# A change to a kernel

A Trainium2 kernel in raw Bass. Each change is traced through the code before it is run; then its result is given, and at the end why.

## The inputs

From the reference program:

~~~python
D_MODEL = 1024
BATCH = 1
SEQ = 512
DEPTH = 2
N_EVEN = (DEPTH + 1) // 2
N_ODD = DEPTH // 2
GDN_HEAD_DIM = 128
GDN_WIDTH = D_MODEL // 2
GDN_HEADS = GDN_WIDTH // GDN_HEAD_DIM
CONV_K = 4
CHUNK = 64
S5_WIDTH = D_MODEL - GDN_WIDTH
S5_GROUP = 16
S5_GROUPS = S5_WIDTH // S5_GROUP
S5_STATE = 64
SB_HEAD_DIM = 128
SB_HEADS = D_MODEL // SB_HEAD_DIM
QBLOCK = 128
FFN_HIDDEN = -(-8 * D_MODEL // (3 * 256)) * 256
EVEN_IN = 4 * GDN_WIDTH + 2 * GDN_HEADS + S5_WIDTH
NORM_EPS = 1e-6
kernel_name = "hybrid_gdn_s5_stickbreak_adaln"
~~~

The reference program's inputs, by name, type and shape:

~~~text
x: float32 [1, 512, 1024]
c: float32 [1, 1024]
ada_w: float32 [2, 1024, 6144]
ada_b: float32 [2, 6144]
norm_mix_w: float32 [2, 1024]
norm_ffn_w: float32 [2, 1024]
ffn_w_in: float32 [2, 1024, 5632]
ffn_w_out: float32 [2, 2816, 1024]
hy_w_in: float32 [1, 1024, 2568]
hy_conv_w: float32 [1, 4, 1536]
hy_a_log: float32 [1, 4]
hy_dt_bias: float32 [1, 4]
hy_head_norm_w: float32 [1, 128]
s5_lam_re: float32 [1, 32, 64]
s5_lam_im: float32 [1, 32, 64]
s5_log_dt: float32 [1, 32]
s5_b_re: float32 [1, 32, 64, 16]
s5_b_im: float32 [1, 32, 64, 16]
s5_c_re: float32 [1, 32, 16, 64]
s5_c_im: float32 [1, 32, 16, 64]
s5_d: float32 [1, 512]
s5_glu_w: float32 [1, 512, 512]
s5_glu_b: float32 [1, 512]
hy_w_out: float32 [1, 1024, 1024]
sb_w_in: float32 [1, 1024, 3072]
sb_w_out: float32 [1, 1024, 1024]
final_norm_w: float32 [1024]
~~~

## The kernel

This version passes the check below. Parts that the changes do not touch are left out, as marked.

~~~python
from contextlib import ExitStack
import numpy as np
import concourse.bass as bass
from concourse import mybir
F32 = mybir.dt.float32
F32R = mybir.dt.float32r
I32 = mybir.dt.int32
ALU = mybir.AluOpType
ACT = mybir.ActivationFunctionType
AX = mybir.AxisListType
P = 128
T = 512
D = 1024
KT = D // P
TT = T // P
# ... lines 16 to 20 left out
G, GH, GP = 32, 16, 64
PAIRS = G // 2
SC = 8
# ... lines 24 to 26 left out
B_U, B_QKV, B_Z, B_GLU, B_OUT0, B_FF0 = 0, 4, 16, 20, 24, 32
FF_UNITS = 2 * (HALVES[0] + HALVES[1]) + 2 * 16
B_SB = B_FF0 + FF_UNITS
# ... lines 30 to 50 left out
def trunk(nc, x, c, ada_w, ada_b, norm_mix_w, norm_ffn_w, ffn_w_in, ffn_w_out, hy_w_in, hy_conv_w,
# ... lines 52 to 55 left out
    with ctx:
        base = -(-nc.sbuf_base // 64) * 64
        def at(name, offset, shape, dt=F32):
            return nc.alloc_sbuf_tensor_at(name, shape, dt, offset=base + round(offset * KB))
        h = at("h", 0, [P, KT, T])
        raw = [at(f"raw{s}", 16 + 8 * s, [P, 2048]) for s in range(2)]
        whi = [at(f"whi{s}", 32 + 8 * s, [P, 2048], F32R) for s in range(2)]
        wlo = [at(f"wlo{s}", 48 + 8 * s, [P, 2048], F32R) for s in range(2)]
        hn_hi = at("hn_hi", 64, [P, KT, T], F32R)
        hn_lo = at("hn_lo", 80, [P, KT, T], F32R)
# ... lines 66 to 68 left out
        ada1_acc = at("ada1_acc", 168, [P, 3072])
        x_tok = at("x_tok", 64, [P, TT, D])
        x_sq = at("x_sq", 154, [P, TT, D])
# ... lines 72 to 78 stand in the diff
        bb_re, bb_im = (at(n, 117 + i, [P, PAIRS, GH]) for i, n in enumerate(("bb_re", "bb_im")))
        w_ba = at("w_ba", 119, [P, KT, 8])
        w_ba_hi, w_ba_lo = at("w_ba_hi", 119.25, [P, KT, 8], F32R), at("w_ba_lo", 119.5, [P, KT, 8], F32R)
        u_perm = at("u_perm", 96, [P, 4, SC, NC])
        v_re = at("v_re", 120, [P, PAIRS, SC + 1, GH])
        v_im = at("v_im", 129, [P, PAIRS, SC + 1, GH])
        m_in = at("m_in", 138, [P, G, P])
        u_rows = at("u_rows", 154, [P, G, NC])
        m_pair, u_pair = (t[:, :, :].rearrange("p (i two) m -> p i two m", two=2) for t in (m_in, u_rows))
        wt_re = at("wt_re", 178, [P, PAIRS, SC, GH])
# ... lines 89 to 95 stand in the diff
                        for i, n in enumerate(("pw_re", "pw_im")))
        f_co = at("f_co", 177.375, [P, 2, PAIRS])
        y_s5 = at("y_s5", 162, [P, 4, SC, NC])
# ... lines 99 to 127 left out
        ident, ones, triu, tril, below = (small(n, [P, P])
# ... lines 129 to 131 left out
        tmp = [small(f"tmp{i}", [P, T]) for i in range(2)]
        S = at("S", 194.5, [P, NH, P])
# ... lines 134 to 137 left out
        vec_a, vec_b = at("vec_a", 174.0, [96, P]), at("vec_b", 174.5, [93, P])
        ba_row = at("ba_row", 136, [8, T])
        vb = small("vb", [P, 93])
        ada_bias = small("ada_bias", [P, 96])
        mod = small("mod", [P, 96])
        c_col, c_act = small("c_col", [P, 8]), small("c_act", [P, 8])
        n_scale = small("n_scale", [P, KT])
        cst = small("cst", [P, 2])
        ss, rstd = small("ss", [P, TT]), small("rstd", [P, TT])
        ba = small("ba", [P, TT, 8])
# ... lines 148 to 155 left out
        lam = at("lam", 184, [P, 12, PAIRS])
        q_pw = at("q_pw", 200.5, [P, 2, SC, PAIRS])
        g_tq = at("g_tq", 176.0, [P, 4, PAIRS])
        bb_t = at("bb_t", 175.0, [P, PAIRS, GH])
        both_re, both_im = at("both_re", 112, [P, PAIRS, 48]), at("both_im", 115, [P, PAIRS, 48])
# ... lines 161 to 167 stand in the diff
        flat = banks[:, :, :].rearrange("p b t -> p (b t)")
        u_dram = nc.dram_tensor("u_rows_dram", [SC, W, NC], F32, kind="Internal").ap()
        y_dram = nc.dram_tensor("y_rows_dram", [SC, W, NC], F32, kind="Internal").ap()
        def sem(name):
            return ctx.enter_context(nc.semaphore(name))
        raw_in = [sem(f"raw{s}_loaded") for s in range(2)]
        hi_done, lo_done = sem("weights_hi_done"), sem("weights_lo_done")
        block_done, block_free = sem("block_done"), sem("block_free")
        x_in, vec_in, c_in, lam_in, bc_in, gdn_in = (sem(n) for n in (
# ... lines 177 to 179 left out
        vec_t, vec_ready, c_ready = sem("vectors_turned"), sem("vectors_ready"), sem("c_ready")
        x_t, x_done = sem("x_turned"), sem("x_copied")
        xn_tok, xn_t, xn_done = sem("x_normed"), sem("x_normed_turned"), sem("x_normed_copied")
        ada0_ld = [sem(f"ada0_loaded{s}") for s in range(2)]
        first_ld = [sem(f"ada_first{g}_loaded") for g in range(8)]
        ba_rows, ba_copied = sem("ba_rows_summed"), sem("ba_rows_copied")
        ada1_ld = [sem(f"ada1_loaded{s}") for s in range(2)]
        both_done = sem("both_groups_ready")
        sq_zero, shift_sum = sem("square_sums_zeroed"), sem("shift_columns_summed")
        ada_used, mod_sum, mod_done = sem("ada_tiles_used"), sem("mod_summed"), sem("mod_ready")
        sq_done, sq_added, ss_done = sem("squares_ready"), sem("squares_added"), sem("mean_square_ready")
        sd_done, diag_done, rb_done = sem("norm_root_ready"), sem("norm_diag_ready"), sem("norm_rows_ready")
        h_scaled, hi_norm, hn_done = sem("h_scaled"), sem("hn_hi_done"), sem("hn_done")
        dve_step, act_step, pool_step = sem("dve_steps"), sem("act_steps"), sem("pool_steps")
        dt_done, lam_exp, lam_trig = (sem(n) for n in ("dt_ready", "lambda_angles", "lambda_trig"))
        lam_t, pw_done, c_t, c_done, bb_done, v_done, wt_done, wt_t_done, w_done = (sem(n) for n in (
            "powers_turned", "powers_ready", "c_turned", "c_ready_s5", "b_bar_ready", "v_ready",
            "w_rows_ready", "w_turned", "w_ready"))
        m_zero, k_sum, k_done, m_done = (sem(n) for n in (
            "m_zeroed", "taps_summed", "taps_ready", "m_ready"))
        u_out, u_in, p_sum, p_done, scan_done = (sem(n) for n in (
# ... lines 201 to 206 left out
        ba_in, ba_split, ba_sum = (sem(n) for n in (
# ... lines 208 to 232 left out
        g_abs, g_ln, beta_done, o_red, oz_done, glu_hi = (sem(n) for n in (
# ... lines 234 to 260 left out
        def _(sp):
            def load_slot(n, s, views, first=False):
                if not first:
                    sp.wait_ge(lo_done, n - 1)
                for dst, src in views:
                    sp.dma_start(dst, src).then_inc(raw_in[s], 16)
            def cols(wt, col, k=KT, width=256):
                def views(s):
                    half = k // 2
                    dst = raw[s][:, 0:k * width].rearrange("p (k m) -> p k m", k=k)
                    src = wt[:, bass.ds(col, width)].rearrange("(k p) m -> p k m", p=P)
                    return [(dst[:, 0:half, :], src[:, 0:half, :]), (dst[:, half:k, :], src[:, half:k, :])]
                return views
            def ada0_tile(part, t):
                n = 8 * part + t
                if n >= 18:
                    sp.wait_ge(ada_used, n - 1)
                src = ada_w[0].rearrange("(p t) n -> p t n", t=8)[:, t, part * D:(part + 1) * D]
                sp.dma_start(ada0_in[n % 2][:, :], src).then_inc(ada0_ld[n % 2], 16)
# ... lines 280 to 284 left out
            for g in range(8):
# ... lines 286 to 288 left out
                if g == 3:
                    load_slot(0, 0, cols(w, U0)(0), first=True)
            load_slot(1, 1, cols(w, U0 + 256)(1), first=True)
            for s in range(2):
                load_slot(2 + s, s, cols(w, 256 * s)(s))
            sp.wait_ge(hn_done, KT)
            sp.dma_start(skip[:, :, :].rearrange("p g h -> p (g h)"), s5_d.to_broadcast([GH, W]))\
              .then_inc(skip_in, 16)
            for t in range(4):
# ... lines 298 to 308 stand in the diff
                ada0_tile(2, t)
                if t % 4 == 3:
                    load_slot(8 + t // 4, t // 4, cols(w, 256 * (6 + t // 4))(t // 4))
            for t in range(2):
                ada0_tile(3, t)
            sp.wait_ge(k_done, 8)
            sp.wait_ge(skip_done, 1)
            for j in range(1, SC):
                sp.dma_start(m_in[j * GH:(j + 1) * GH, :, j * GH:P],
                             m_in[0:GH, :, 0:P - j * GH]).then_inc(m_done, 16)
# ... lines 319 to 325 left out
            for i in range(SC):
# ... lines 327 to 329 left out
                sp.dma_start(y_dram[i].rearrange("(g h) c -> h g c", h=GH),
                             u_rows[i * GH:(i + 1) * GH, :, :]).then_inc(y_out, 16)
# ... lines 332 to 338 left out
            def ffn(layer, slot):
                first = 0
                for half, n_f in enumerate(HALVES):
                    def in_slots(i):
                        for s in range(2):
                            sp.wait_ge(lo_done, slot + 2 * i + s - 1)
                            dst = raw[s][:, :].rearrange("p (k two m) -> p k two m", k=KT, two=2)
                            for two in range(2):
                                src = ffn_w_in[layer][:, bass.ds(two * F + (first + s) * P + i * 256, P)]
                                sp.dma_start(dst[:, :, two, :], src.rearrange("(k p) m -> p k m", p=P))\
                                  .then_inc(raw_in[s], 16)
# ... lines 350 to 382 left out
        def _(pe):
# ... lines 384 to 387 left out
            def gemm(b, s, j, rhs_hi, rhs_lo, k_tiles=KT, width=256, units=1, last_tile=None):
                mh = whi[s][:, 0:k_tiles * width].rearrange("p (k m) -> p k m", k=k_tiles)
                ml = wlo[s][:, 0:k_tiles * width].rearrange("p (k m) -> p k m", k=k_tiles)
                c0, c1 = j * P, (j + 1) * P
                for k in range(k_tiles):
                    if last_tile is not None and k == k_tiles - 1:
                        pe.wait_ge(block_free, last_tile)
                    last = pass3(bank[b][:, :], mh[:, k, c0:c1], ml[:, k, c0:c1],
                                 rhs_hi[:, k, :], rhs_lo[:, k, :], k == 0, k == k_tiles - 1)
                last.then_inc(block_done, units)
            def slot_ready(n):
                pe.wait_ge(lo_done, n + 1)
            def four_blocks(slot, unit, rhs_hi, rhs_lo, k_tiles=KT, first=False):
                for s in range(2):
                    slot_ready(slot + s)
                    for j in range(2):
                        r = 2 * s + j
                        if not first:
                            pe.wait_ge(block_free, unit + r - 3)
                        gemm(r, s, j, rhs_hi, rhs_lo, k_tiles)
# ... lines 408 to 420 left out
            def norm(n, mods=()):
# ... lines 422 to 432 left out
                if mods:
                    pe.wait_ge(ada_used, 64)
# ... lines 435 to 440 left out
                if mods:
                    last.then_inc(mod_sum, 1)
            def mod_parts(part, accs, n_used, b=7):
                for n, acc in enumerate(accs):
                    pe.wait_ge(ada_used, n_used[n])
# ... lines 446 to 449 left out
                last.then_inc(mod_sum, 1)
# ... lines 451 to 455 left out
            def shift_tile(t):
                pe.wait_ge(first_ld[t // 2], 16)
                if t == 0:
                    pe.wait_ge(c_ready, 1)
                    pe.wait_ge(sq_zero, 1)
                    pe.matmul(bank[4][:, 0:KT], ones[:, :], sq_sum[:, 0:KT], start=True, stop=False)
                for k in range(KT):
                    last = pe.matmul(bank[4][:, k:k + 1], ada_first[t // 4][:, t % 4, k * P:(k + 1) * P],
                                     c_act[:, t:t + 1], start=False, stop=t == 7 and k == KT - 1)
                if t == 7:
                    last.then_inc(shift_sum, 1)
            pe.wait_ge(x_in, 16 * TT)
            for k in range(KT):
                if k >= 4:
                    pe.wait_ge(x_done, k - 3)
                for t in range(TT):
                    last = pe.transpose(bank[k % 4][:, t * P:(t + 1) * P], x_tok[:, t, k * P:(k + 1) * P],
# ... lines 473 to 486 stand in the diff
                if k >= 4:
                    pe.wait_ge(xn_done, k - 3)
                for t in range(TT):
# ... lines 490 to 495 stand in the diff
            as_tiles_come(0, B_U, 0, (0, 1), lambda w_: w_[:, :].rearrange("p (k two m) -> p k two m", k=KT, two=2))
            pe.wait_ge(lam_exp, 1)
            pe.wait_ge(ba_split, 2)
            for k in range(KT):
                last = pass3(bank[5][0:8, :], w_ba_hi[:, k, :], w_ba_lo[:, k, :], hn_hi[:, k, :],
                             hn_lo[:, k, :], k == 0, k == KT - 1)
            last.then_inc(ba_rows, 1)
            slot_ready(1)
            for j in range(2):
                gemm(2 + j, 1, j, hn_hi, hn_lo)
            pe.wait_ge(c_raw_in, 16 * 4)
            for part, b in enumerate((4, 6)):
# ... lines 508 to 527 stand in the diff
            for part in range(2):
                for hb in range(2):
                    b = 4 + 2 * part + hb
                    for r in range(8):
                        for par in range(2):
                            i = 8 * hb + r
                            last = pe.matmul(bank[b][64 * par:64 * par + 64, r * NC:(r + 1) * NC],
                                             w_in[2 * part + hb][:, r, 64 * par:64 * par + 64],
                                             u_rows[:, 2 * i + par, :], start=True, stop=True)
                    last.then_inc(p_sum, 1)
            def squares_summed(w_, heads):
                for hd in heads:
                    pe.wait_ge(qk_sq, NH * w_ + hd + 1)
                    for c_ in range(TT):
                        last = pe.matmul(bank[6 - w_][:, TT * hd + c_:TT * hd + c_ + 1],
                                         tmp_o[hd % 2][:, c_ * P:(c_ + 1) * P], ones[:, 0:1],
                                         start=True, stop=True)
                    last.then_inc(qk_sum, 1)
            def ba_turned():
                pe.wait_ge(p_done, 4)
                pe.wait_ge(ba_copied, 1)
                for t in range(TT):
# ... lines 550 to 564 stand in the diff
                pe.wait_ge(g_abs, 1)
                pe.wait_ge(both_done, 1)
                pe.wait_ge(p_done, 4)
                pe.wait_ge(block_free, B_QKV + 6)
                for r in range(4):
                    for q, b in enumerate(TAP_BANKS):
                        pe.matmul(bank[b][0:48, r * P:(r + 1) * P], both_re[:, 4 * q + r, :],
                                  v_re[:, 4 * q + r, 0:SC, :], start=True, stop=False)
# ... lines 573 to 580 left out
                gl = g_log[:, :, :].rearrange("p c h -> p (c h)")
                pe.matmul(bank[7][:, 340:356], triu[:, :], gl, start=True, stop=True)
                pe.matmul(bank[7][:, 356:372], ones[:, :], gl, start=True, stop=True).then_inc(gc_sum, 1)
            def after_first():
                squares_summed(0, (2, 3))
                gate_sums()
            blocks_then(4, B_QKV + 4, {0: ba_turned, 2: lambda: squares_summed(0, (0, 1))})
            taps()
            pe.wait_ge(k_done, 2)
            blocks_then(6, B_QKV + 8, {0: after_first, 2: lambda: squares_summed(1, (0, 1))})
            pe.wait_ge(gc_diff, 1)
            blocks_then(8, B_Z, {0: lambda: squares_summed(1, (2, 3)),
                                 1: lambda: mod_parts(2, ada0_acc, (24, 32))})
# ... lines 594 to 606 left out
            pe.wait_ge(mod_done, 2)
# ... lines 608 to 621 left out
            pe.wait_ge(m_done, 16 * (SC - 1))
# ... lines 623 to 760 left out
            def ffn(layer, slot, unit, n):
                for half, n_f in enumerate(HALVES):
# ... lines 763 to 784 left out
                    slot, unit = slot + n_f, unit + 2 * n_f
# ... lines 786 to 804 left out
                    slot, unit = slot + 8, unit + 16
# ... lines 806 to 808 left out
            def project(p_, m):
                kind, j = m // 2, m % 2
                s, unit = (p_ + kind) % 2, B_SB + 6 * p_ + m
# ... lines 812 to 942 left out
        def _(act):
            count = [0]
            def step(ins):
                count[0] += 1
                ins.then_inc(act_step, 1)
                act.wait_ge(act_step, count[0])
# ... lines 949 to 959 left out
            act.dma_start(vec_a[:, :], ada_b.rearrange("l (k p) -> (l k) p", p=P)).then_inc(vec_in, 16)
            act.dma_start(vec_b[NMIX:NMIX + 16, :], norm_mix_w.rearrange("l (k p) -> (l k) p", p=P))\
               .then_inc(vec_in, 16)
            act.dma_start(vec_b[NFFN:NFFN + 16, :], norm_ffn_w.rearrange("l (k p) -> (l k) p", p=P))\
               .then_inc(vec_in, 16)
            act.wait_ge(lam_in, 48)
            act.activation(lam_raw[:, 2, :].rearrange("i (two p) -> i two p", two=2),
                           lam_raw[:, 3, 0:2].unsqueeze(2).to_broadcast([16, 2, GP]), ACT.Exp).then_inc(dt_done, 1)
            act.dma_start(vec_b[NFIN:NFIN + 8, :], final_norm_w.rearrange("(k p) -> k p", p=P))\
               .then_inc(vec_in, 16)
            act.dma_start(vec_b[GLUB:GLUB + 4, :], s5_glu_b[0].rearrange("(k p) -> k p", p=P))\
               .then_inc(vec_in, 16)
            act.dma_start(vec_b[HNW:HNW + 1, :], hy_head_norm_w).then_inc(vec_in, 16)
            act.dma_start(vec_b[CONV:CONV + 48, :], hy_conv_w[0].rearrange("j (b p) -> (j b) p", p=P))\
               .then_inc(vec_in, 16)
            act.wait_ge(c_in, 16)
            act.activation(c_act[:, :], c_col[:, :], ACT.Silu).then_inc(c_ready, 1)
            def c_parts():
                act.wait_ge(c_t, 1)
# ... lines 979 to 983 left out
                last.then_inc(c_done, 1)
# ... lines 985 to 988 left out
            act.wait_ge(consts, 1)
            act.wait_ge(ss_done, 1)
            act.activation(rstd[:, :], ss[:, :], ACT.Sqrt, bias=EPS_C, scale=1.0 / D).then_inc(sd_done, 1)
# ... lines 992 to 1008 stand in the diff
                act.wait_ge(raw_in[s], raw_value(n))
                if not first:
                    act.wait_ge(block_done, 2 * (n - 1))
                act.activation(whi[s][:, 0:width], raw[s][:, 0:width], ACT.Copy).then_inc(hi_done, 1)
            def hi_at(n0, i, per, s, width=2048):
                act.wait_ge(raw_in[s], 32 * (n0 // 2 + 1) + 16 * per * i)
                act.wait_ge(block_done, 2 * (n0 - 1) + 2 * per * i)
                act.activation(whi[s][:, 0:width], raw[s][:, 0:width], ACT.Copy).then_inc(hi_done, 1)
            def raw_value(n):
                return 32 * (n // 2 + 1)
            def norm_hi(n, shift, tiles=range(KT)):
                for k in tiles:
                    act.wait_ge(h_scaled, 8 * n + k + 1)
                    act.activation(hn_hi[:, k, :], tmp[k % 2][:, :], ACT.Identity,
                                   bias=mod[:, shift + k:shift + k + 1]).then_inc(hi_norm, 1)
# ... lines 1024 to 1026 left out
            def square(value, n, m, i=None):
                at_ = m if i is None else m + 4 * i
                act.wait_ge(block_free, value)
                act.wait_ge(sq_added, 8 * n + at_)
                act.activation(sq[:, :], h[:, at_, :], ACT.Square).then_inc(sq_done, 1)
            act.wait_ge(h_scaled, 1)
            for k in range(KT):
                act.activation(hn_hi[:, k, :], x_n[:, k, :], ACT.Identity, bias=mod[:, k:k + 1],
                               scale=n_scale[:, k:k + 1]).then_inc(hi_norm, 1)
            hi(1, 1, first=True)
            act.wait_ge(ba_rows, 1)
            act.activation(ba_row[:, :], bank[5][0:8, :], ACT.Copy).then_inc(ba_copied, 1)
            act.wait_ge(gdn_in, 32)
            act.activation(neg_a[:, :], neg_a[:, :], ACT.Exp).then_inc(neg_a_done, 1)
            for r in range(4):
                act.wait_ge(block_done, B_U + r + 1)
                act.activation(u_perm[:, r, :, :], perm(bank[r]), ACT.Copy).then_inc(block_free, 1)
# ... lines 1044 to 1053 left out
            def qkv(i):
                def tap(r):
                    act.wait_ge(block_done, B_QKV + 4 * i + r + 1)
                    if i == 0 and r == 0:
                        act.wait_ge(u_out, 64)
                    w3 = vb[:, CONV + 36 + r + 4 * i:CONV + 37 + r + 4 * i]
                    act.activation(conv[:, i, r, :], bank[r], ACT.Identity, scale=w3).then_inc(conv_tap, 1)
                def silu(r):
                    act.wait_ge(block_free, B_QKV + 4 * i + r + 1)
                    act.activation(conv[:, i, r, :], conv[:, i, r, :], ACT.Silu).then_inc(silu_done, 1)
                def squares_of_last(r):
                    if i > 0:
# ... lines 1066 to 1088 stand in the diff
                act.activation(dst[:, 8 * (q % 2):8 * (q % 2) + 8, :],
                               bank[4 + q].rearrange("p (i c) -> p i c", c=NC), ACT.Copy).then_inc(p_done, 1)
            qkv(1)
            act.wait_ge(g_abs, 1)
            step(act.activation(g_t[0][:, :, :], g_t[0][:, :, :], ACT.Exp, scale=-1.0))
            act.activation(g_t[0][:, :, :], g_t[0][:, :, :], ACT.Ln, bias=ONE_C).then_inc(g_ln, 1)
            act.activation(beta[:, :, :], ba[:, :, 0:NH], ACT.Sigmoid).then_inc(beta_done, 1)
            act.wait_ge(m_zero, 1)
            for q, b in enumerate(TAP_BANKS):
                act.wait_ge(k_sum, q + 1)
                for par in range(2):
                    rows = slice(32 * par, 32 * par + GH)
                    act.activation(m_pair[0:GH, 4 * q:4 * q + 4, par, :],
                                   bank[b][rows, :].rearrange("p (g m) -> p g m", g=4), ACT.Copy).then_inc(k_done, 1)
# ... lines 1103 to 1110 left out
            def drain(name, hd, dst, func=ACT.Copy):
# ... lines 1112 to 1115 left out
            def drain_scaled(name, hd, dst, scale):
# ... lines 1117 to 1129 left out
            for r in range(4):
                act.wait_ge(block_done, B_Z + 4)
                act.activation(z_act[:, r, :], bank[r], ACT.Silu).then_inc(block_free, 1)
# ... lines 1133 to 1183 left out
            def ffn(layer, slot, unit, n):
                act.preload_act_table(ACT.Silu)
                hidden = FT * layer
                for half, n_f in enumerate(HALVES):
# ... lines 1188 to 1196 left out
                    slot, unit, hidden = slot + n_f, unit + 2 * n_f, hidden + n_f
# ... lines 1198 to 1214 left out
                    slot, unit = slot + 8, unit + 16
# ... lines 1216 to 1307 left out
        def _(dve):
            count = [0]
            def step(ins):
                count[0] += 1
                ins.then_inc(dve_step, 1)
                dve.wait_ge(dve_step, count[0])
            TTO, TS, STT = dve.tensor_tensor, dve.tensor_scalar, dve.scalar_tensor_tensor
            MUL, ADD, SUB, MAX, MIN = ALU.mult, ALU.add, ALU.subtract, ALU.max, ALU.min
# ... lines 1316 to 1346 left out
            def ada0_tile(part, t):
                n = 8 * part + t
                acc = ada0_acc[part % 2]
                if n == 8:
                    dve.wait_ge(c_ready, 1)
                if t == 0 and part % 2 == 0 and part > 0:
                    dve.wait_ge(mod_sum, part // 2)
                if n < 16:
                    dve.wait_ge(first_ld[n // 2], 16)
                    src = ada_first[n // 4][:, n % 4, :]
                else:
                    dve.wait_ge(ada0_ld[n % 2], 16 * (n // 2 - 7))
                    src = ada0_in[n % 2][:, :]
                if t == 0:
                    TS(acc[:, :], src, c_act[:, t:t + 1], None, MUL).then_inc(ada_used, 9 if n == 8 else 1)
                else:
                    dve.wait_ge(ada_used, n)
                    STT(acc[:, :], src, c_act[:, t:t + 1], acc[:, :], MUL, ADD)\
                        .then_inc(ada_used, 1)
            def mod_parts(n, part, parts=2):
                dve.wait_ge(mod_sum, n + 1)
                c_ = slice(8 * part, 8 * (part + parts))
                b = 3 if n in (2, 4) else 7
                TTO(mod[:, c_], bank[b][:, c_], ada_bias[:, c_], ADD).then_inc(mod_done, 1)
# ... lines 1371 to 1373 left out
            def lo(n, s, width=2048):
                dve.wait_ge(hi_done, n + 1)
                TTO(wlo[s][:, 0:width], raw[s][:, 0:width], whi[s][:, 0:width].bitcast(F32), SUB)\
                    .then_inc(lo_done, 1)
            def lo_half(n, half):
                dve.wait_ge(hi_done, n + 1)
# ... lines 1380 to 1386 left out
            def norm_apply(n, scale_w, shift, slot=None):
                dve.wait_ge(mod_done, (1, 3, 4, 5)[n])
# ... lines 1389 to 1393 left out
                def scaled(k):
                    if k >= 2:
                        dve.wait_ge(hn_done, 8 * n + k - 1)
                    STT(tmp[k % 2][:, :], h[:, k, :], n_scale[:, k:k + 1], bank[6], MUL, MUL)\
                        .then_inc(h_scaled, 1)
                def rest(k):
                    dve.wait_ge(hi_norm, 8 * n + k + 1)
                    STT(hn_lo[:, k, :], tmp[k % 2][:, :], mod[:, shift + k:shift + k + 1],
                        hn_hi[:, k, :].bitcast(F32), ADD, SUB).then_inc(hn_done, 1)
# ... lines 1403 to 1409 left out
                    lo_half(slot, 1).then_inc(lo_done, 1)
            def norm(n, scale_w, shift, slot=None):
                norm_diag(n)
# ... lines 1413 to 1444 stand in the diff
            step(TTO(re_1, L(6), L(10), MUL))
            step(TTO(im_1, L(6), L(11), MUL))
            step(TS(L(5), re_1, -1.0, None, ADD))
# ... lines 1448 to 1480 left out
            TTO(bb_im[:, :, :], bb_im[:, :, :], t0, ADD).then_inc(bb_done, 1)
# ... lines 1482 to 1484 left out
            def w_rows(part, half):
                a_, b_, dst, op = ((pr, pi, wt_re, SUB), (pi, pr, wt_im, ADD))[part]
                ii = slice(8 * half, 8 * half + 8)
                def b4(x_):
                    return x_[:, ii, :].unsqueeze(2).to_broadcast([P, 8, SC, GH])
                def p4(x_):
                    return x_[:, ii, :].unsqueeze(3).to_broadcast([P, 8, SC, GH])
                d_ = dst[:, ii, :, :]
                t_ = wt_t[:, :].rearrange("p (i j h) -> p i j h", i=8, j=SC)
                if part and not half:
                    dve.wait_ge(wt_done, 1)
                step(TTO(t_, b4(bb_im), p4(b_), MUL))
                step(TTO(d_, b4(bb_re), p4(a_), MUL))
                last = TTO(d_, d_, t_, op)
                if half:
# ... lines 1500 to 1518 stand in the diff
            def conv_block(i, r):
                dve.wait_ge(conv_tap, 4 * i + r + 1)
                for s in range(1, 4):
                    w_ = CONV + 12 * (3 - s) + 4 * i + r
                    d_ = conv[:, i, r, s:T]
                    last = STT(d_, bank[r][:, 0:T - s], vb[:, w_:w_ + 1], d_, MUL, ADD)
                    if s < 3:
                        step(last)
                last.then_inc(block_free, 1)
                if r == 1:
# ... lines 1529 to 1546 stand in the diff
            dve.wait_ge(gdn_in, 32)
            dve.wait_ge(neg_a_done, 1)
            a4 = ba[:, :, NH:2 * NH]
            step(TTO(a4, a4, dt_b[:, :].unsqueeze(1).to_broadcast([P, TT, NH]), ADD))
# ... lines 1551 to 1574 stand in the diff
            dve.tensor_copy(s_fac[:, :, :], bank[7][:, 356:372].rearrange("p (c n) -> p c n", c=TT))
            TTO(k_fac[:, :, :], bank[7][:, 356:372].rearrange("p (c n) -> p c n", c=TT), gc[:, :, :], SUB)\
                .then_inc(gc_diff, 1)
            conv_block(2, 0)
            dve.wait_ge(skip_in, 16)
            dve.wait_ge(k_done, 8)
            step(TTO(skip[:, :, :], skip[:, :, :], ident[0:GH, 0:GH].unsqueeze(1).to_broadcast([GH, G, GH]), MUL))
            TTO(m_in[0:GH, :, 0:GH], m_in[0:GH, :, 0:GH], skip[:, :, :], ADD).then_inc(skip_done, 1)
# ... lines 1583 to 1597 left out
            TS(k_minus[:, :, :], k_gain[:, :, :], -1.0, None, MUL).then_inc(k_cols, 1)
# ... lines 1599 to 1725 left out
            def ffn(layer, slot, unit, n, gate):
                hidden = FT * layer
                for half, n_f in enumerate(HALVES):
# ... lines 1729 to 1749 left out
                    slot, unit, hidden = slot + n_f, unit + 2 * n_f, hidden + n_f
# ... lines 1751 to 1771 left out
                    slot, unit = slot + 8, unit + 16
# ... lines 1773 to 1856 left out
            for t in range(3):
                TS(out_tok[:, t, :], out_tok[:, t, :], rstd[:, t:t + 1], None, MUL).then_inc(tok_dve, 1)
        @block.gpsimd
        def _(pool):
            count = [0]
            def step(ins):
                count[0] += 1
                ins.then_inc(pool_step, 1)
                pool.wait_ge(pool_step, count[0])
            MUL, ADD, SUB = ALU.mult, ALU.add, ALU.subtract
# ... lines 1867 to 1874 left out
            select(ident[:, :], [[-1, P]], 0, 1, ALU.not_equal, 1.0).then_inc(consts, 1)
# ... lines 1876 to 1900 left out
            for part, src in enumerate((s5_c_re, s5_c_im)):
                rows = src[0].rearrange("(q g) h p -> (g h) q p", q=4)
                for two in range(2):
                    pool.dma_start(c_raw[:, part, :, 64 * two:64 * two + 64], rows).then_inc(c_raw_in, 16)
            pool.dma_start(w_ba[:, :, :], hy_w_in[0][:, 4 * W:4 * W + 8].rearrange("(k p) n -> p k n", p=P))\
                .then_inc(ba_in, 16)
# ... lines 1907 to 1915 stand in the diff
            for src, by, dst, n in ((0, 0, 1, 1), (0, 1, 2, 2), (0, 3, 4, 4)):
                ar, ai = q_pw[:, 0, src:src + n, :], q_pw[:, 1, src:src + n, :]
                br = q_pw[:, 0, by:by + 1, :].to_broadcast([P, n, PAIRS])
                bi = q_pw[:, 1, by:by + 1, :].to_broadcast([P, n, PAIRS])
                dr, di = q_pw[:, 0, dst:dst + n, :], q_pw[:, 1, dst:dst + n, :]
                step(pool.tensor_tensor(q_t[:, 0:n, :], ai, bi, MUL))
                step(pool.tensor_tensor(dr, ar, br, MUL))
                step(pool.tensor_tensor(dr, dr, q_t[:, 0:n, :], SUB))
                step(pool.tensor_tensor(q_t[:, 0:n, :], ai, br, MUL))
# ... lines 1925 to 1931 stand in the diff
                n = int(np.prod(shape))
                ta, tb = scan_a[:, 0:n], scan_b[:, 0:n]
                if len(shape) == 2:
# ... lines 1935 to 1968 left out
            for hd in range(NH):
                wait_drained(pool, "lt", hd)
                wait_drained(pool, "at", hd)
                pool.tensor_tensor(DaT[:, hd, :, :], LT[:, hd, :, :],
                                   bd_upper[:, :].unsqueeze(1).to_broadcast([P, TT, P]), MUL).then_inc(dat_done, 1)
# ... lines 1974 to 2008 left out
~~~

## The check

Each version is built for the chip and then run in the instruction-level simulator with its race detector on. The run must end, and the outputs must be finite and agree with the reference within bounds. A version can fail by a data race, a semaphore race, a deadlock, NaN or inf, wrong values, a read of memory that it has not written, or a refusal by the build. The simulator fills memory that was never written with NaN and refuses most reads of bytes that still belong to an earlier tile.

## Change 1, to the kernel above

~~~diff
--- before.py
+++ after.py
@@ -72,7 +72,7 @@
         x_n = at("x_n", 120, [P, KT, T])
         lam_raw = at("lam_raw", 182, [16, 4, P])
         ada_first = [at(f"ada_first{g}", o, [P, 4, D]) for g, o in enumerate((48, 96, 138, 80))]
-        w_in = [at(f"w_in{n}", o, [P, PAIRS // 2, P]) for n, o in enumerate((104, 108, 120, 124))]
+        w_in = [at(f"w_in{n}", o, [P, PAIRS // 2, P]) for n, o in enumerate((104, 108, 138, 142))]
         b_re, b_im = (at(n, 112 + i, [P, PAIRS, GH]) for i, n in enumerate(("b_re", "b_im")))
         c_re, nc_re, nc_im = (at(n, 114 + i, [P, PAIRS, GH])
                               for i, n in enumerate(("c_re", "nc_re", "nc_im")))
@@ -89,7 +89,7 @@
         wt_im = at("wt_im", 162, [P, PAIRS, SC, GH])
         s_re, s_im = at("s_re", 162, [P, PAIRS, NC]), at("s_im", 166, [P, PAIRS, NC])
         c_raw = at("c_raw", 170, [P, 2, 4, P])
-        v_t = at("v_t", 178, [P, PAIRS // 2, SC + 1, GH])
+        v_t = at("v_t", 186, [P, 6, SC + 1, GH])
         wt_t = at("wt_t", 186, [P, 1024])
         scan_a, scan_b = at("scan_a", 170, [P, 49 * PAIRS]), at("scan_b", 173.125, [P, 49 * PAIRS])
         pw_re, pw_im = (at(n, 176.25 + 0.5625 * i, [P, SC + 1, PAIRS])
@@ -161,7 +161,7 @@
         tmp_o = [sq, diag[:, :, :].rearrange("p c i -> p (c i)")]
         assert base + cursor[0] * KB <= nc.sbuf_usable_end, cursor
         EPS_C, ONE_C = cst[:, 0:1], cst[:, 1:2]
-        TAP_BANKS = (1, 7, 4, 5)
+        TAP_BANKS, W_BANKS = (1, 7, 4, 5), (5, 7, 4)
         CONV, NMIX, NFFN, NFIN, GLUB, HNW = 0, 48, 64, 80, 88, 92
         banks = ctx.enter_context(nc.psum_tensor("banks", [P, 8, T], F32))
         bank = [banks[:, i, :] for i in range(8)]
@@ -298,11 +298,12 @@
                 sp.wait_ge(block_free, B_U + t + 1)
                 sp.dma_start(u_dram[:, t * P:(t + 1) * P, :].rearrange("j p c -> p j c"),
                              u_perm[:, t, :, :]).then_inc(u_out, 16)
+            load_slot(4, 0, cols(w, 256 * 2)(0))
             sp.wait_ge(u_out, 64)
             for j in range(SC):
                 sp.dma_start(u_rows[j * GH:(j + 1) * GH, :, :],
                              u_dram[j].rearrange("(g h) c -> h g c", h=GH)).then_inc(u_in, 16)
-            for n in range(4, 8):
+            for n in range(5, 8):
                 load_slot(n, n % 2, cols(w, 256 * (n - 2))(n % 2))
             sp.wait_ge(v_done, 1)
             for t in range(8):
@@ -473,14 +474,10 @@
                                         ident[:, :])
                 last.then_inc(x_t, 1)
                 if k == 3:
-                    for t in range(2):
-                        shift_tile(t)
-            for t in range(2, 8):
-                shift_tile(t)
-                if t == 5:
-                    pe.wait_ge(vec_in, 16 * 7)
-                    pe.transpose(bank[7][:, 96:192], vec_a[:, :], ident[0:96, 0:96])
-                    pe.transpose(bank[7][:, 192:285], vec_b[:, :], ident[0:93, 0:93]).then_inc(vec_t, 1)
+                    shift_tile(0)
+                    shift_tile(1)
+            shift_tile(2)
+            shift_tile(3)
             for k in range(KT):
                 pe.wait_ge(xn_tok, TT)
                 pe.wait_ge(x_done, min(KT, k + 5))
@@ -490,6 +487,12 @@
                     last = pe.transpose(bank[k % 4][:, t * P:(t + 1) * P], x_tok[:, t, k * P:(k + 1) * P],
                                         ident[:, :])
                 last.then_inc(xn_t, 1)
+            for t in range(4, 8):
+                shift_tile(t)
+                if t == 5:
+                    pe.wait_ge(vec_in, 16 * 7)
+                    pe.transpose(bank[7][:, 96:192], vec_a[:, :], ident[0:96, 0:96])
+                    pe.transpose(bank[7][:, 192:285], vec_b[:, :], ident[0:93, 0:93]).then_inc(vec_t, 1)
             pe.wait_ge(vec_ready, 1)
             mod_parts(1, ada0_acc[1:2], (16,))
             pe.wait_ge(xn_done, KT)
@@ -508,20 +511,30 @@
                 for q in range(4):
                     last = pe.transpose(bank[b][:, q * P:(q + 1) * P], c_raw[:, part, q, :], ident[:, :])
             last.then_inc(c_t, 1)
-            four_blocks(2, B_QKV, hn_hi, hn_lo)
-            pe.wait_ge(wt_done, 2)
-            pe.wait_ge(c_done, 1)
-            pe.wait_ge(ba_copied, 1)
-            for q in range(8):
-                src = (wt_re, wt_im)[q // 4]
-                b = 4 + q % 3
-                if q >= 3:
-                    pe.wait_ge(w_done, q - 2)
-                for r in range(4):
-                    i = 4 * (q % 4) + r
-                    last = pe.transpose(bank[b][:, r * P:(r + 1) * P],
-                                        src[:, i, :, :].rearrange("p j h -> p (j h)"), ident[:, :])
-                last.then_inc(wt_t_done, 1)
+            def w_turned(first, n):
+                pe.wait_ge(wt_done, 2)
+                pe.wait_ge(ba_copied, 1)
+                for q in range(first, first + n):
+                    src = (wt_re, wt_im)[q // 4]
+                    if q == 2:
+                        pe.wait_ge(c_done, 1)
+                    if q >= 3:
+                        pe.wait_ge(w_done, q - 2)
+                    for r in range(4):
+                        i = 4 * (q % 4) + r
+                        last = pe.transpose(bank[W_BANKS[q % 3]][:, r * P:(r + 1) * P],
+                                            src[:, i, :, :].rearrange("p j h -> p (j h)"), ident[:, :])
+                    last.then_inc(wt_t_done, 1)
+            def blocks_then(slot, unit, then):
+                for s in range(2):
+                    slot_ready(slot + s)
+                    for j in range(2):
+                        r = 2 * s + j
+                        pe.wait_ge(block_free, unit + r - 3)
+                        gemm(r, s, j, hn_hi, hn_lo)
+                        if r in then:
+                            then[r]()
+            blocks_then(2, B_QKV, {0: lambda: w_turned(0, 3), 1: lambda: w_turned(3, 3), 2: lambda: w_turned(6, 2)})
             pe.wait_ge(w_done, 8)
             pe.wait_ge(mod_done, 1)
             pe.wait_ge(u_in, 16 * SC)
@@ -550,15 +563,6 @@
                     last = pe.transpose(bank[7][:, 300 + 8 * t:308 + 8 * t], ba_row[:, t * P:(t + 1) * P],
                                         ident[0:8, 0:8])
                 last.then_inc(ba_sum, 1)
-            def blocks_then(slot, unit, then):
-                for s in range(2):
-                    slot_ready(slot + s)
-                    for j in range(2):
-                        r = 2 * s + j
-                        pe.wait_ge(block_free, unit + r - 3)
-                        gemm(r, s, j, hn_hi, hn_lo)
-                        if r in then:
-                            then[r]()
             def taps():
                 pe.wait_ge(bb_done, 1)
                 pe.wait_ge(v_done, 1)
@@ -992,17 +996,18 @@
             for k in range(KT):
                 act.wait_ge(x_t, k + 1)
                 act.activation(h[:, k, :], bank[k % 4], ACT.Copy).then_inc(x_done, 1)
+                if k == 3:
+                    act.wait_ge(lam_exp, 1)
+                    act.activation(lam[:, 11, :], lam[:, 8, :], ACT.Sin)
+                    act.activation(lam[:, 10, :], lam[:, 7, :], ACT.Sin).then_inc(lam_trig, 1)
             act.wait_ge(diag_done, 1)
             for t in range(TT):
                 act.activation(x_tok[:, t, :], x_tok[:, t, :], ACT.Copy, scale=rstd[:, t:t + 1]).then_inc(xn_tok, 1)
-            act.wait_ge(lam_exp, 1)
-            act.activation(lam[:, 11, :], lam[:, 8, :], ACT.Sin)
-            act.activation(lam[:, 10, :], lam[:, 7, :], ACT.Sin).then_inc(lam_trig, 1)
-            act.wait_ge(raw_in[0], 32)
-            act.activation(whi[0][:, :], raw[0][:, :], ACT.Copy).then_inc(hi_done, 1)
             for k in range(KT):
                 act.wait_ge(xn_t, k + 1)
                 act.activation(x_n[:, k, :], bank[k % 4], ACT.Copy).then_inc(xn_done, 1)
+            act.wait_ge(raw_in[0], 32)
+            act.activation(whi[0][:, :], raw[0][:, :], ACT.Copy).then_inc(hi_done, 1)
             act.wait_ge(ba_in, 16)
             act.activation(w_ba_hi[:, :, :], w_ba[:, :, :], ACT.Copy).then_inc(ba_split, 1)
             def hi(n, s, width=2048, first=False):
@@ -1066,23 +1071,30 @@
                         squares(4 * (i - 1) + r)
                         squares(4 * (i - 1) + r + 1)
                 tap(0)
+                if i == 0:
+                    w_copied(0, 3)
                 tap(1)
                 squares_of_last(0)
                 silu(0)
                 hi_at(4, i, 2, 0)
+                if i == 0:
+                    w_copied(3, 3)
                 tap(2)
                 silu(1)
+                if i == 0:
+                    w_copied(6, 2)
                 tap(3)
                 squares_of_last(2)
                 silu(2)
                 hi_at(5, i, 2, 1)
                 silu(3)
+            def w_copied(first, n):
+                for q in range(first, first + n):
+                    act.wait_ge(wt_t_done, q + 1)
+                    act.activation(w_in[q // 2][:, 4 * (q % 2):4 * (q % 2) + 4, :],
+                                   bank[W_BANKS[q % 3]].rearrange("p (i m) -> p i m", i=4), ACT.Copy)\
+                       .then_inc(w_done, 1)
             qkv(0)
-            for q in range(8):
-                act.wait_ge(wt_t_done, q + 1)
-                act.activation(w_in[q // 2][:, 4 * (q % 2):4 * (q % 2) + 4, :],
-                               bank[4 + q % 3].rearrange("p (i m) -> p i m", i=4), ACT.Copy)\
-                   .then_inc(w_done, 1)
             for q in range(4):
                 act.wait_ge(p_sum, q + 1)
                 dst = (s_re, s_im)[q // 2]
@@ -1413,32 +1425,6 @@
                 norm_apply(n, scale_w, shift, slot)
             dve.wait_ge(sd_done, 1)
             dve.reciprocal(rstd[:, :], rstd[:, :]).then_inc(diag_done, 1)
-            for t in range(4):
-                ada0_tile(1, t)
-            dve.wait_ge(vec_t, 1)
-            dve.tensor_copy(ada_bias[:, :], bank[7][:, 96:192])
-            dve.tensor_copy(vb[:, :], bank[7][:, 192:285]).then_inc(vec_ready, 1)
-            for t in range(4, 8):
-                ada0_tile(1, t)
-            dve.wait_ge(shift_sum, 1)
-            lo(0, 0)
-            dve.wait_ge(mod_sum, 1)
-            TTO(mod[:, 0:8], bank[4][:, 0:KT], ada_bias[:, 0:8], ADD)
-            TTO(mod[:, 8:16], bank[7][:, 8:16], ada_bias[:, 8:16], ADD).then_inc(mod_done, 1)
-            dve.wait_ge(mod_done, 1)
-            step(STT(n_scale[:, :], mod[:, 8:16], 1.0, vb[:, NMIX:NMIX + 8], ADD, MUL))
-            dve.wait_ge(xn_done, KT)
-            for k in range(KT):
-                if k >= 2:
-                    dve.wait_ge(hn_done, k - 1)
-                TS(tmp[k % 2][:, :], x_n[:, k, :], n_scale[:, k:k + 1], mod[:, k:k + 1], MUL, ADD)\
-                    .then_inc(h_scaled, 1)
-                dve.wait_ge(hi_norm, k + 1)
-                dve.wait_ge(h_scaled, k + 1)
-                TTO(hn_lo[:, k, :], tmp[k % 2][:, :], hn_hi[:, k, :].bitcast(F32), SUB).then_inc(hn_done, 1)
-            dve.wait_ge(ba_split, 1)
-            TTO(w_ba_lo[:, :, :], w_ba[:, :, :], w_ba_hi[:, :, :].bitcast(F32), SUB).then_inc(ba_split, 1)
-            lo(1, 1)
             dve.wait_ge(lam_trig, 1)
             dve.wait_ge(pw0_done, 1)
             re_1, im_1 = pw_re[:, 1, :], pw_im[:, 1, :]
@@ -1500,19 +1486,52 @@
                     last.then_inc(wt_done, 1)
                 else:
                     step(last)
-            def v_rows(which, half):
-                ii = slice(8 * half, 8 * half + 8)
+            w_rows(0, 0)
+            w_rows(0, 1)
+            for t in range(4):
+                ada0_tile(1, t)
+            dve.wait_ge(vec_t, 1)
+            dve.tensor_copy(ada_bias[:, :], bank[7][:, 96:192])
+            dve.tensor_copy(vb[:, :], bank[7][:, 192:285]).then_inc(vec_ready, 1)
+            for t in range(4, 8):
+                ada0_tile(1, t)
+            dve.wait_ge(shift_sum, 1)
+            lo(0, 0)
+            dve.wait_ge(mod_sum, 1)
+            TTO(mod[:, 0:8], bank[4][:, 0:KT], ada_bias[:, 0:8], ADD)
+            TTO(mod[:, 8:16], bank[7][:, 8:16], ada_bias[:, 8:16], ADD).then_inc(mod_done, 1)
+            dve.wait_ge(mod_done, 1)
+            step(STT(n_scale[:, :], mod[:, 8:16], 1.0, vb[:, NMIX:NMIX + 8], ADD, MUL))
+            dve.wait_ge(xn_done, KT)
+            for k in range(KT):
+                if k >= 2:
+                    dve.wait_ge(hn_done, k - 1)
+                TS(tmp[k % 2][:, :], x_n[:, k, :], n_scale[:, k:k + 1], mod[:, k:k + 1], MUL, ADD)\
+                    .then_inc(h_scaled, 1)
+                dve.wait_ge(hi_norm, k + 1)
+                dve.wait_ge(h_scaled, k + 1)
+                TTO(hn_lo[:, k, :], tmp[k % 2][:, :], hn_hi[:, k, :].bitcast(F32), SUB).then_inc(hn_done, 1)
+            dve.wait_ge(ba_split, 1)
+            TTO(w_ba_lo[:, :, :], w_ba[:, :, :], w_ba_hi[:, :, :].bitcast(F32), SUB).then_inc(ba_split, 1)
+            lo(1, 1)
+            w_rows(1, 0)
+            w_rows(1, 1)
+            lo(2, 0)
+            lo(3, 1)
+            def v_rows(which, chunk):
+                ii = slice((0, 6, 11)[chunk], (6, 11, 16)[chunk])
+                n = ii.stop - ii.start
                 def c4(x_):
-                    return x_[:, ii, :].unsqueeze(2).to_broadcast([P, 8, SC + 1, GH])
+                    return x_[:, ii, :].unsqueeze(2).to_broadcast([P, n, SC + 1, GH])
                 def p4(x_):
-                    return x_[:, :, ii].rearrange("p k i -> p i k").unsqueeze(3).to_broadcast([P, 8, SC + 1, GH])
+                    return x_[:, :, ii].rearrange("p k i -> p i k").unsqueeze(3).to_broadcast([P, n, SC + 1, GH])
                 dst, a_, b_ = ((v_re, c_re, nc_im), (v_im, nc_im, nc_re))[which]
-                t_, d_ = v_t[:, :, :, :], dst[:, ii, :, :]
+                t_, d_ = v_t[:, 0:n, :, :], dst[:, ii, :, :]
                 dve.wait_ge(c_done, 1)
                 step(TTO(t_, c4(b_), p4(pw_im), MUL))
                 step(TTO(d_, c4(a_), p4(pw_re), MUL))
                 last = TTO(d_, d_, t_, ADD)
-                if which and half:
+                if which and chunk == 2:
                     last.then_inc(v_done, 1)
                 else:
                     step(last)
@@ -1529,18 +1548,26 @@
                     lo(4 + 2 * i, 0)
                 if r == 3:
                     lo(5 + 2 * i, 1)
-            w_rows(0, 0)
-            lo(2, 0)
-            w_rows(0, 1)
-            lo(3, 1)
-            w_rows(1, 0)
+            dve.wait_ge(wt_done, 2)
+            v_rows(0, 0)
             conv_block(0, 0)
-            w_rows(1, 1)
-            for r in range(1, 4):
-                conv_block(0, r)
-            dve.wait_ge(p_sum, 4)
-            v_rows(0, 0)
             v_rows(0, 1)
+            conv_block(0, 1)
+            v_rows(0, 2)
+            conv_block(0, 2)
+            v_rows(1, 0)
+            conv_block(0, 3)
+            v_rows(1, 1)
+            v_rows(1, 2)
+            dve.wait_ge(v_done, 1)
+            for src_, dst_, last_ in ((bb_re, both_re, 0), (bb_im, both_im, 1)):
+                step(dve.memset(dst_[:, :, :], 0.0))
+                dve.tensor_copy(dst_[0:64, :, 0:GH], src_[0:64, :, :])
+                last = dve.tensor_copy(dst_[64:P, :, 32:48], src_[64:P, :, :])
+                if last_:
+                    last.then_inc(both_done, 1)
+                else:
+                    step(last)
             conv_block(1, 0)
             dve.wait_ge(ba_sum, 1)
             step(dve.tensor_copy(ba[:, :, :], bank[7][:, 300:332].rearrange("p (c n) -> p c n", c=TT)))
@@ -1551,24 +1578,17 @@
             step(TS(g_t[0][:, :, :], a4, -1.0, None, MUL))
             TTO(g_t[0][:, :, :], g_t[0][:, :, :], a4, MAX).then_inc(g_abs, 1)
             conv_block(1, 1)
-            v_rows(1, 0)
+            for t in range(2):
+                ada0_tile(2, t)
             conv_block(1, 2)
-            v_rows(1, 1)
-            dve.wait_ge(v_done, 1)
-            for src_, dst_, last_ in ((bb_re, both_re, 0), (bb_im, both_im, 1)):
-                step(dve.memset(dst_[:, :, :], 0.0))
-                dve.tensor_copy(dst_[0:64, :, 0:GH], src_[0:64, :, :])
-                last = dve.tensor_copy(dst_[64:P, :, 32:48], src_[64:P, :, :])
-                if last_:
-                    last.then_inc(both_done, 1)
-                else:
-                    step(last)
+            for t in range(2, 4):
+                ada0_tile(2, t)
             conv_block(1, 3)
             dve.wait_ge(g_ln, 1)
             step(STT(g_t[1][:, :, :], a4, 0.0, g_t[0][:, :, :], MAX, ADD))
             STT(g_log[:, :, :], g_t[1][:, :, :], -1.0,
                 neg_a[:, :].unsqueeze(1).to_broadcast([P, TT, NH]), MUL, MUL).then_inc(g_done, 1)
-            for t in range(8):
+            for t in range(4, 8):
                 ada0_tile(2, t)
             dve.wait_ge(gc_sum, 1)
             step(dve.tensor_copy(gc[:, :, :], bank[7][:, 340:356].rearrange("p (c n) -> p c n", c=TT)))
@@ -1907,9 +1927,8 @@
             pool.dma_start(neg_a[:, :], hy_a_log.to_broadcast([P, NH]))\
                 .then_inc(gdn_in, 16)
             pool.dma_start(dt_b[:, :], hy_dt_bias.to_broadcast([P, NH])).then_inc(gdn_in, 16)
-            pool.wait_ge(ada_used, 12)
-            pool.memset(m_in[:, :, :], 0.0).then_inc(m_zero, 1)
             pool.wait_ge(pw_done, 1)
+            pool.wait_ge(shift_sum, 1)
             pool.tensor_copy(q_pw[:, 0, 0, :], pw_re[:, SC, :])
             step(pool.tensor_copy(q_pw[:, 1, 0, :], pw_im[:, SC, :]))
             q_t = g_tq[:, :, :]
@@ -1925,7 +1944,7 @@
                 step(pool.tensor_tensor(di, ar, bi, MUL))
                 step(pool.tensor_tensor(di, di, q_t[:, 0:n, :], ADD))
             pool.wait_ge(p_done, 4)
-            pool.wait_ge(c_t, 1)
+            pool.memset(m_in[:, :, :], 0.0).then_inc(m_zero, 1)
             xr = s_re[:, :, :].rearrange("p i (b s) -> p i b s", s=8)
             xi = s_im[:, :, :].rearrange("p i (b s) -> p i b s", s=8)
             def advance(dr, di, sr, si, cr, ci, shape):
~~~

### Trace

**1. Hunks.**
- `w_in[2]`, `w_in[3]` move from 120/124 to 138/142.
- `v_t` moves from 178 to 186 and shrinks to 6 pairs.
- `W_BANKS = (5, 7, 4)` is added.
- SP: slot 4 is loaded before the `u_out` wait; the loop starts at 5.
- PE: shift tiles 4–7 and the vector transposes go after the normed-x transposes. `blocks_then` moves up, and the W transposes (`w_turned`) are split 3/3/2 between the QKV gemms.
- ACT: the two Sins move into the x copies at k = 3, and the slot 0 high part moves later. The W copies (`w_copied`) are spread inside `qkv(0)`.
- DVE: powers, B-bar and `w_rows(0, *)` come before ada part 1, and `w_rows(1, *)` after the norm. `v_rows` runs in chunks 0–6, 6–11, 11–16 among `conv_block(0, *)`. The `both_*` build comes before `conv_block(1, 0)`, and ada part 2 is spread out.
- Pool: the `m_in` memset moves behind `p_done` 4; the `ada_used` 12 and `c_t` waits go, and a `shift_sum` wait appears.

**2. `w_in` at 138–146.** Each tile is 8·128·4 = 4096 bytes. `ada_first[2]` (138–154) is read by DVE for n = 8..11. `w_copied` reaches q = 4 only after `wt_t_done` 5, whose transposes wait `wt_done` 2, and that comes from `w_rows(1, 1)`, after `ada0_tile(1, *)`. The last ada tile's `ada_used` 16 is also needed by `mod_parts(1, ...)` on PE ahead of this. The other neighbour is `m_in` (138–154). Its memset now follows `pool.wait_ge(p_done, 4)`, and p_done comes after the matmuls that read `w_in`. ACT's tap copies still wait `m_zero`. Closed.

**3. ACT Sins at k = 3.** Could `lam_exp` depend on later x copies? PE transposes for k = 4..7 wait `x_done` 1 to 4, raised before the Sins; the normed-x transposes wait `xn_tok`, raised after the x loop, so a `lam_t` behind those would hang. The printed PE loop holds no `lam_t`, and its printed successors hold none either. DVE's `lam_exp` increment is in left-out lines. The printed run from `sd_done` to `lam_trig` does not contain it, so it precedes `sd_done`, which ACT supplies before the x loop. No cycle shows.

**4. W transposes and copies, by hand.**
- PE: gemm 0, then q = 0, 1, 2 into banks 5, 7, 4. Bank 5 is covered by `ba_copied`. Bank 7's DVE reads precede `wt_done` 2. Bank 4 held a C transpose, covered by `c_done` at q = 2.
- ACT: `tap(0)`, then `w_copied(0, 3)` gives `w_done` 3.
- PE: gemm 1, then q = 3, 4, 5 need `w_done` 1, 2, 3.
- ACT: `tap(1)`, then `silu(0)` waits `conv_block(0, 0)`. `hi_at(4, 0, 2, 0)` waits `raw_in[0]` at 96, met by the early slot 4 load after `lo_done` 3, and `block_done` 6, met by gemm 1. Then `w_copied(3, 3)`.
- PE: gemm 2, then q = 6, 7 need `w_done` 4, 5.
- ACT: `tap(2)`, then `silu(1)` waits `conv_block(0, 1)`, whose `lo(4, 0)` needs `hi_done` 5, already issued by `hi_at(4, ...)`. Then `w_copied(6, 2)` and `tap(3)`.

The chain runs forward; no deadlock.

**5. `v_t` and `wt_t`.** `v_t` is 6·9·16·4 = 3456 bytes at 186, inside `wt_t` (186–190). Both are used by DVE only, with `step` between and `dve.wait_ge(wt_done, 2)` before the first `v_rows`. Chunk lengths 6, 5, 5 fit.

**6. The destinations of `v_rows`, moved earlier.** `v_re` is 16·9·16·4 = 9216 bytes: 120–129. `v_im` is 129–138. What else lives in 120–138?
- `x_n` at 120–136: ACT's reads end with `hi_norm` 8, which DVE waited for; DVE's own reads precede `hn_done`. Closed.
- The old `w_in[2]`, `w_in[3]` at 120–128 are gone from there, which, together with `v_t` moving off `wt_re` (178–186), explains the dropped `dve.wait_ge(p_sum, 4)` before `v_rows(0, 0)`.
- `ba_row = at("ba_row", 136, [8, T])`: 512·4 = 2048 bytes, 136–138, partitions 0–7. This lies inside `v_im`.

**7. Who orders `ba_row` against `v_im`?** One pair of `v_im` is 576 bytes. Chunk 1 covers pairs 6..10, bytes 3456–6336, ending at 135.19: clear. Chunk 2 covers pairs 11..15, bytes 6336–9216, that is 135.19–138. It covers all of `ba_row`.

ACT writes it: `act.activation(ba_row[:, :], bank[5][0:8, :], ACT.Copy).then_inc(ba_copied, 1)`, before `qkv(0)`. PE reads it in `ba_turned`: transposes of `ba_row[:, t * P:(t + 1) * P]` for t = 0..3, then `last.then_inc(ba_sum, 1)`.

Before the change, `v_rows(1, 0)` and `v_rows(1, 1)` stood after `dve.wait_ge(ba_sum, 1)`, so the read was finished. Now `v_rows(1, 2)` stands before `conv_block(1, 0)` and that wait.

**8. Does another wait supply the order?** DVE's waits before the write are `wt_done` 2, `c_done` 1 and `conv_tap` up to 4. `conv_tap` 4 comes from `tap(3)`, which follows `block_done` B_QKV+4, the last gemm of `blocks_then(2, ...)`. On PE, `ba_turned` comes later still: after the state matmuls, after gemm 0 of `blocks_then(4, ...)`, and behind `pe.wait_ge(p_done, 4)`. So the read need not precede the write.

The other direction: `p_done` 4 is raised by ACT after `qkv(0)`, whose `silu(3)` waits `block_free` B_QKV+4 from `conv_block(0, 3)`. `slot_ready(4)` asks for `lo_done` 5, from `conv_block(0, 1)`. Neither reaches `v_rows(1, 2)`. `v_done` is waited on PE only in `taps`, after `ba_turned`.

The two accesses are therefore unordered. The Trainium skill's overview calls unsynced concurrent access to the same memory a real hazard, since engines synchronise only through semaphores. After `conv_block(0, 3)` DVE goes straight through chunks 1 and 2, while ACT still has `silu(3)`, four state copies and their waits, so the write probably lands first and the transposes take V values as the gate rows.

**9. Remaining places.** `both_re` and `both_im` (112–118) are built after `v_rows(1, 2)`, so the C tiles are finished with, and `bb_re` at 117 is copied before `both_im` is cleared. `ada0_tile(2, t)` loads still wait `v_done`; by then `conv_block(0, 3)` implies `tap(3)`, hence all W copies, so `wt_re` is free. The addresses of `ada0_in` and `ada0_acc` are left out. Pool's dropped `c_t` wait is covered by `p_done` 4, which follows `c_done` through `w_turned`. `wt_re` (178–186) now overwrites `lam` (184) earlier, but DVE does this after B-bar and behind its `lam_trig` wait for ACT's Sins; DVE's own other uses are partly in left-out lines.

**10. Weighing.** No deadlock was found, and no operand is illegal. The `ba_row`/`v_im` overlap is unordered on every schedule: DVE's write of `v_im` pairs 11..15 against PE's transposes of `ba_row`. Wrong gates would follow too, but the race detector should meet the pair first. The forecast is a data race in SBUF at 136–138 KB, partitions 0–7.

Verdict before the run: it fails with a data race (chance of passing: 4 in 100).

### Result

The version failed with a data race.

~~~text
RaceCondition: Single-core race (core 0)
WRITE(v_im_87) without proper synchronization with prior op READ(ba_row_160) which is PE instruction #487, but this WRITE is only synchronized with PE instructions through #398.
Prior Instruction I-1486 :  PE Matmult wait:S[ba_rows_copied]>=1 out=[dt.float32@banks_set+3884:[[4096, 128], [1, 8]]] in=[dt.float32@ident_142_set:[[128, 8], [1, 8]], dt.float32@ba_row_160_set:[[512, 8], [1, 128]]] start_tensor_calc=True stop_tensor_calc=True is_transpose=True tile_size=(32, 128) tile_position=(0, 0) 
Current Instruction I-7417 : DVE TensorTensor wait:S[dve_steps]>=104 out=[dt.float32@v_im_87_set+1584:[[2304, 128], [1, 720]]] in=[dt.float32@nc_im_79_set+176:[[256, 128], [16, 5], [0, 9], [1, 16]], dt.float32@pw_re_99_set+11:[[144, 128], [1, 5], [16, 9], [0, 16]]] op=AluOpType.mult  update:S[dve_steps]++1
~~~

## Trying a fix

Steps 7 and 8 found it: PE #487 is a `ba_turned` transpose reading `ba_row`; the DVE write starting at `v_im` element 1584, pair 11, is `v_rows(1, 2)`. DVE must wait for `ba_sum` before that chunk; moving `ba_row` would need space that the printed lines do not prove free.

~~~diff
--- before.py
+++ after.py
@@ -1559,4 +1559,5 @@
             conv_block(0, 3)
             v_rows(1, 1)
+            dve.wait_ge(ba_sum, 1)
             v_rows(1, 2)
             dve.wait_ge(v_done, 1)
~~~

`ba_sum` follows all four `ba_row` transposes, so the write becomes ordered. The new risk is a cycle: PE needs `lo_done` 5 and `p_done` 4 first. DVE has supplied its shares through `conv_block(0, 3)`, and neither needs `v_done`. Chunks 0 and 1 end below 136 KB. No tile grows. Hidden races remain possible around the early `wt_re` writes and the `ada0` buffers, whose addresses are left out, but a pass is more likely. Chance of passing: 80 in 100.

The patched version passed the check.

The pass confirms that the added `ba_sum` wait closes the reported race and brings no deadlock; the patched version was not run on a chip. The patch cures the fault. It gives up the overlap of `v_rows(1, 2)` and the `both_*` build with the state matmuls and the first gemm of `blocks_then(4, ...)`; the rest of the change stays. The older `ba_sum` wait after `conv_block(1, 0)` is now redundant.

## Why change 1 failed

The rule is the overview in the Trainium skill: engines run unsynchronised, and unsynced access to the same memory is a real hazard. Before change 1, program order on DVE protected these lines, since both `v_rows(1, ...)` calls stood after the wait that `ba_turned` answers. A chip could thus turn V values into gates; not run.

The trace in hindsight. The forecast of a data race was right. Steps 7 and 8 decided it: the overlap, and the wait that no longer stood before the write.

Step 8 is false in "DVE's waits before the write are `wt_done` 2, `c_done` 1 and `conv_tap` up to 4": `lo(4, 0)` and `lo(5, 1)` also wait `hi_done` 5 and 6, and each `step` waits `dve_step`. None of these orders the write after `ba_turned`, so the finding stands.

Its "the write probably lands first" was a guess; the message lists the read as prior.

Step 3's placing of `lam_exp`, and step 9 on `ada0_in` and `lam`, rested on left-out lines; the pass of the patched version, which keeps those lines, leaves no simulator failure there.

To carry over. When a change moves a write ahead of a wait on the same engine, list every buffer whose address range overlaps the written one, and check that every read or write of it on another engine that the wait ordered before the moved write is still ordered before that write.
